# Reordering the Pool engine's early DMA queue: when the gate-bias rows and the adaLN weight quarters are issued, and the waits that go with them

A Trainium2 kernel in raw Bass, reviewed for correctness before it was run.

## The reference

~~~python
import math
import jax, jax.numpy as jnp
from jax import lax
import numpy as np
D_MODEL = 1024
BATCH = 1
SEQ = 512
DEPTH = 1
HEAD_DIM = 64
MIX_WIDTH = D_MODEL
DIFF_VDIM = 2 * HEAD_DIM
DIFF_HEADS = (MIX_WIDTH // 2) // DIFF_VDIM
SB_HEADS = (MIX_WIDTH // 2) // HEAD_DIM
DIFF_QK = DIFF_HEADS * 2 * HEAD_DIM
DIFF_V = DIFF_HEADS * DIFF_VDIM
SB_W = SB_HEADS * HEAD_DIM
IN_COLS = 2 * DIFF_QK + DIFF_V + 3 * SB_W
Q_BLOCK = 128
N_GROUPS = 4
EXPERTS_PER_GROUP = 8
TOP_K_IN_GROUP = 2
D_EXPERT = 256
N_MOD = 6
EPS = 1e-6
kernel_name = "hymba_diff_stickbreak_hmoe_block"
def rms_norm(x, g):
    xf = x.astype(jnp.float32)
    y = xf * lax.rsqrt(jnp.mean(xf * xf, axis=-1, keepdims=True) + EPS)
    return (y * g.astype(jnp.float32)).astype(x.dtype)
def modulate(h, shift, scale):
    return h * (1.0 + scale[:, None, :]) + shift[:, None, :]
def alibi_slopes(n_heads):
    return 2.0 ** (-8.0 * jnp.arange(1, n_heads + 1, dtype=jnp.float32) / n_heads)
def diff_attention(q, k, v, lam):
    B, H, _, S, d = q.shape
    nb = S // Q_BLOCK
    slopes = alibi_slopes(H)
    spos = jnp.arange(S)
    qb = q.reshape(B, H, 2, nb, Q_BLOCK, d).transpose(3, 0, 1, 2, 4, 5)
    def one_block(args):
        q_blk, i = args
        tpos = i * Q_BLOCK + jnp.arange(Q_BLOCK)
        dist = tpos[:, None] - spos[None, :]
        s = jnp.einsum('bhmqd,bhmkd->bhmqk', q_blk, k).astype(jnp.float32)
        bias = -slopes[:, None, None, None] * dist.astype(jnp.float32)
        s = jnp.where(dist >= 0, s + bias, -jnp.inf)
        p = jax.nn.softmax(s, axis=-1)
        a = p[:, :, 0] - lam * p[:, :, 1]
        return jnp.einsum('bhqk,bhkd->bhqd', a.astype(v.dtype), v)
    out = lax.map(one_block, (qb, jnp.arange(nb)))
    return out.transpose(1, 0, 3, 2, 4).reshape(B, S, H, v.shape[-1])
def stick_breaking_attention(q, k, v):
    B, H, S, d = q.shape
    nb = S // Q_BLOCK
    scale = 1.0 / math.sqrt(d)
    spos = jnp.arange(S)
    qb = q.reshape(B, H, nb, Q_BLOCK, d).transpose(2, 0, 1, 3, 4)
    def one_block(args):
        q_blk, i = args
        tpos = i * Q_BLOCK + jnp.arange(Q_BLOCK)
        mask = spos[None, :] < tpos[:, None]
        z = jnp.einsum('bhqd,bhkd->bhqk', q_blk, k).astype(jnp.float32) * scale
        log_beta = jax.nn.log_sigmoid(z)
        log_rem = jnp.where(mask, jax.nn.log_sigmoid(-z), 0.0)
        suffix = lax.cumsum(log_rem, axis=3, reverse=True) - log_rem
        a = jnp.where(mask, jnp.exp(log_beta + suffix), 0.0)
        return jnp.einsum('bhqk,bhkd->bhqd', a.astype(v.dtype), v)
    out = lax.map(one_block, (qb, jnp.arange(nb)))
    return out.transpose(1, 0, 3, 2, 4).reshape(B, S, H, d)
def hier_moe(h, w_group, b_group, w_erouter, b_expert, w1, w3, w2):
    B, S, D = h.shape
    ht = h.reshape(B * S, D)
    g_logits = (ht @ w_group + b_group).astype(jnp.float32)
    p_group = jax.nn.softmax(g_logits, axis=-1)
    _, g_sel = lax.top_k(g_logits, 1)
    gate_group = jnp.take_along_axis(p_group, g_sel, axis=-1)
    g_sel = g_sel[:, 0]
    e_all = (jnp.einsum('td,gde->tge', ht, w_erouter) + b_expert).astype(jnp.float32)
    e_logits = jnp.take_along_axis(e_all, g_sel[:, None, None], axis=1)[:, 0]
    top_vals, top_idx = lax.top_k(e_logits, TOP_K_IN_GROUP)
    top_w = jax.nn.softmax(top_vals, axis=-1)
    within = jnp.sum(jax.nn.one_hot(top_idx, EXPERTS_PER_GROUP, dtype=jnp.float32)
                     * top_w[..., None], axis=1)
    combine = (gate_group[:, :, None]
               * jax.nn.one_hot(g_sel, N_GROUPS, dtype=jnp.float32)[:, :, None]
               * within[:, None, :]).astype(ht.dtype)
    out = jnp.zeros_like(ht)
    for g in range(N_GROUPS):
        hg = jax.nn.silu(jnp.einsum('td,edf->tef', ht, w1[g])) * jnp.einsum('td,edf->tef', ht, w3[g])
        out = out + jnp.einsum('tef,efd->td', hg * combine[:, g, :, None], w2[g])
    return out.reshape(B, S, D)
def setup_inputs(seed: int = 0) -> dict:
    key = jax.random.key(seed)
    ks = jax.random.split(key, 24)
    f32 = jnp.float32
    L, D, d = DEPTH, D_MODEL, HEAD_DIM
    G, E, F = N_GROUPS, EXPERTS_PER_GROUP, D_EXPERT
    nrm = lambda k, shape, s: jax.random.normal(k, shape, f32) * s
    return {
        "x": nrm(ks[0], (BATCH, SEQ, D), 1.0),
        "c": nrm(ks[1], (BATCH, D), 1.0),
        "w_ada": nrm(ks[2], (L, D, N_MOD * D), 0.5 * D ** -0.5),
        "b_ada": nrm(ks[3], (L, N_MOD * D), 0.02),
        "g_attn": 1.0 + nrm(ks[4], (L, D), 0.05),
        "w_in": nrm(ks[5], (L, D, IN_COLS), D ** -0.5),
        "q_norm_g": 1.0 + nrm(ks[6], (L, d), 0.05),
        "k_norm_g": 1.0 + nrm(ks[7], (L, d), 0.05),
        "lambda_q1": nrm(ks[8], (L, d), 0.1),
        "lambda_k1": nrm(ks[9], (L, d), 0.1),
        "lambda_q2": nrm(ks[10], (L, d), 0.1),
        "lambda_k2": nrm(ks[11], (L, d), 0.1),
        "diff_out_g": 1.0 + nrm(ks[12], (L, DIFF_VDIM), 0.05),
        "sb_out_g": 1.0 + nrm(ks[13], (L, d), 0.05),
        "w_out": nrm(ks[14], (L, MIX_WIDTH, D), MIX_WIDTH ** -0.5),
        "g_ffn": 1.0 + nrm(ks[15], (L, D), 0.05),
        "w_group": nrm(ks[16], (L, D, G), D ** -0.5),
        "b_group": nrm(ks[17], (L, G), 0.01),
        "w_erouter": nrm(ks[18], (L, G, D, E), D ** -0.5),
        "b_expert": nrm(ks[19], (L, G, E), 0.01),
        "w1": nrm(ks[20], (L, G, E, D, F), D ** -0.5),
        "w3": nrm(ks[21], (L, G, E, D, F), D ** -0.5),
        "w2": nrm(ks[22], (L, G, E, F, D), F ** -0.5),
    }
def reference(x, c, w_ada, b_ada, g_attn, w_in, q_norm_g, k_norm_g,
              lambda_q1, lambda_k1, lambda_q2, lambda_k2, diff_out_g, sb_out_g,
              w_out, g_ffn, w_group, b_group, w_erouter, b_expert, w1, w3, w2):
    B, S, D = x.shape
    d = HEAD_DIM
    qk_scale = 1.0 / math.sqrt(d)
    for layer in range(DEPTH):
        lambda_init = 0.8 - 0.6 * math.exp(-0.3 * layer)
        mod = jax.nn.silu(c) @ w_ada[layer] + b_ada[layer]
        sh_a, sc_a, gt_a, sh_f, sc_f, gt_f = jnp.split(mod, N_MOD, axis=-1)
        h = modulate(rms_norm(x, g_attn[layer]), sh_a, sc_a)
        proj = h @ w_in[layer]
        cuts = np.cumsum([DIFF_QK, DIFF_QK, DIFF_V, SB_W, SB_W])
        dq, dk, dv, sq, sk, sv = jnp.split(proj, cuts.tolist(), axis=-1)
        dq = dq.reshape(B, S, DIFF_HEADS, 2, d).transpose(0, 2, 3, 1, 4)
        dk = dk.reshape(B, S, DIFF_HEADS, 2, d).transpose(0, 2, 3, 1, 4)
        dq = rms_norm(dq, q_norm_g[layer]) * qk_scale
        dk = rms_norm(dk, k_norm_g[layer])
        dv = dv.reshape(B, S, DIFF_HEADS, DIFF_VDIM).transpose(0, 2, 1, 3)
        lam = (jnp.exp(jnp.sum(lambda_q1[layer] * lambda_k1[layer]).astype(jnp.float32))
               - jnp.exp(jnp.sum(lambda_q2[layer] * lambda_k2[layer]).astype(jnp.float32))
               + lambda_init)
        a_out = diff_attention(dq, dk, dv, lam)
        a_out = rms_norm(a_out, diff_out_g[layer]) * (1.0 - lambda_init)
        a_out = a_out.reshape(B, S, DIFF_V)
        sq = sq.reshape(B, S, SB_HEADS, d).transpose(0, 2, 1, 3)
        sk = sk.reshape(B, S, SB_HEADS, d).transpose(0, 2, 1, 3)
        sv = sv.reshape(B, S, SB_HEADS, d).transpose(0, 2, 1, 3)
        b_out = stick_breaking_attention(sq, sk, sv)
        b_out = rms_norm(b_out, sb_out_g[layer]).reshape(B, S, SB_W)
        y = jnp.concatenate([a_out, b_out], axis=-1) @ w_out[layer]
        x = x + gt_a[:, None, :] * y
        h = modulate(rms_norm(x, g_ffn[layer]), sh_f, sc_f)
        y = hier_moe(h, w_group[layer], b_group[layer], w_erouter[layer], b_expert[layer],
                     w1[layer], w3[layer], w2[layer])
        x = x + gt_f[:, None, :] * y
    return x
_drawn_inputs = setup_inputs
def setup_inputs(seed=0):
    import zlib
    import numpy as np
    out = dict(_drawn_inputs(seed))
    spreads = {}
    factors = {'g_attn': 3.439,
     'q_norm_g': 6.832,
     'k_norm_g': 7.317,
     'lambda_q1': 4.368,
     'lambda_k1': 8.0,
     'lambda_q2': 8.0,
     'diff_out_g': 5.338,
     'sb_out_g': 4.548,
     'g_ffn': 3.164,
     'b_group': 8.0,
     'b_expert': 8.0}
    for name, (base, spread) in spreads.items():
        noise = np.random.default_rng([zlib.crc32(name.encode()), seed]).standard_normal(out[name].shape)
        drawn = base * np.exp(spread * noise) if base else spread * noise
        out[name] = __import__('jax').numpy.asarray(drawn.astype(out[name].dtype))
    for name, factor in factors.items():
        out[name] = (out[name] * factor).astype(out[name].dtype)
    return out
~~~

## The kernel before

This version passed the check below.

Parts that the change does not touch are left out, as marked.

~~~python
from contextlib import ExitStack
import concourse.bass as bass
from concourse import mybir
F32 = mybir.dt.float32
F32R = mybir.dt.float32r
BF16 = mybir.dt.bfloat16
I32 = mybir.dt.int32
ALU = mybir.AluOpType
ACT = mybir.ActivationFunctionType
X = mybir.AxisListType.X
P = 128
T = 512
D = 1024
NT = T // P
KD = D // P
HD = 64
DH = 4
SH = 8
G = 4
EG = 8
E = G * EG
F = 256
FC = F // P
NR = G + G * EG
C = 64
MAXOV = 2 * T // (C + 1)
NQ = E // 2
NQOV = (MAXOV + 1) // 2
NCOL = NQ + NQOV
R = 3
SKIP = 60000
EPS = 1e-6
LAMBDA_INIT = 0.2
ZOFF = {0: 0, 1: 512, 3: 896, 2: 1024}
ZCOLS = 1280
XT_BANK = (2, 3, 4, 5, 6, 7, 1, 2)
def plan_jobs():
# ... lines 38 to 49 left out
    order = head + [job for s in range(20) for job in ended[s]]
    return head, steps, ended, {j: n for n, j in enumerate(order)}
SHIFT_A, SCALE_A, GATE_A, SHIFT_F, SCALE_F, GATE_F = range(6)
DIFF_STEPS, STICK_0 = NT * DH + 2, NT * DH
STEPS = STICK_0 + SH + 5
def fin_step(f):
    return 4 * f + 5
def plan_transposes():
    order = []
    for s in range(STEPS):
        if 1 <= s <= NT * DH:
            order.append(("unit", s - 1))
        order += [("fin", f) for f in range(DH) if s == fin_step(f) + 2]
    return order, {w: n for n, w in enumerate(order)}
def plan_releases(job_no):
    freed, count = {}, [0, 0]
# ... lines 66 to 72 left out
def hymba_block(nc, x, c, w_ada, b_ada, g_attn, w_in, q_norm_g, k_norm_g, lambda_q1, lambda_k1,
# ... lines 74 to 79 left out
    xn_dram = nc.dram_tensor("xn_rows", (T, D), F32, kind="Internal").ap()
    y_dram = nc.dram_tensor("pair_rows", (2 * T, D), F32, kind="Internal").ap()
    with ExitStack() as ctx:
        def sb(name, shape, dt=F32):
            return ctx.enter_context(nc.sbuf_tensor(name, shape, dt))
# ... lines 85 to 90 left out
        def sem(name):
            return ctx.enter_context(nc.semaphore(name))
# ... lines 93 to 97 left out
        mixT = placed_sb("mixT", [P, KD, T])
        gates = sb("gates", [P, 2, D])
        alibi = sb("alibi", [P, DH, T])
        work = placed_sb("work", [P, 8192])
# ... lines 102 to 186 left out
        banks = ctx.enter_context(nc.psum_tensor("banks", [P, 8, 512], F32))
        zps = [banks[:, 3 * r:3 * r + 3, :].rearrange("p b k -> p (b k)") for r in range(2)]
        x_in = [sem(f"x_in{t}") for t in range(NT)]
        c_in, params_in, gate_bias_in = sem("c_in"), sem("params_in"), sem("gate_bias_in")
        wr_ready = sem("wr_ready")
        first_in = [sem(f"first_in{n}") for n in range(8)]
        mod_params_in = sem("mod_params_in")
        piece_in = [sem("piece_in0"), sem("piece_in1")]
        quarter_in = [sem("quarter_in0"), sem("quarter_in1")]
        scale_used = sem("scale_used")
        consts_ready, memset_ready = sem("consts_ready"), sem("memset_ready")
        silu_c, shift_used, ada_used = sem("silu_c"), sem("shift_used"), sem("ada_used")
# ... lines 199 to 243 left out
        w2_v = w2.rearrange("l g e (f p) n -> (l g e) p f n", p=P)
        b_cols_v = b_ada.rearrange("l (v p k) -> (l p) v k", v=6, k=KD)
        w2_dst = [s[2].rearrange("p (f n) -> p f n", f=FC) for s in slots]
        def piece(n):
            w = stage[:, n % 2, :].rearrange("p (k n) -> p k n", k=KD if n < 6 else 4)
            return w, piece_in[n % 2], 16 * (n // 2 + 1)
        def quarter(v, i):
            n = 4 * (v - 2) + i
# ... lines 252 to 255 left out
        scale_w = [stage[:, 2, :].rearrange("p (k n) -> p k n", k=4),
                   stage[:, 1, :].rearrange("p (k n) -> p k n", k=4)]
        def row(v):
            return v.rearrange("l n -> (l n)").partition_broadcast(P)
        wr_raw = wrA[:].rearrange("p k r -> p (k r)")
# ... lines 261 to 268 left out
        for g in range(G):
            params.append((wr_raw[:, KD * (G + g * EG):KD * (G + (g + 1) * EG)],
                           w_erouter[:, g].rearrange("l (p k) e -> (l p) (k e)", k=KD)))
        for n, v in enumerate((lambda_q1, lambda_k1, lambda_q2, lambda_k2)):
            params.append((lam_in[:, n, :], row(v)))
        for m in range(2):
            part = slice(m * HD, (m + 1) * HD)
# ... lines 276 to 278 left out
        N_PARAMS = len(params)
# ... lines 280 to 284 left out
        IN_LAST = {0: ("qk", 3), 1: ("qk", 7), 2: ("v", 3, 0), 3: ("sq", 3), 4: ("sk", 3), 5: ("v", 3, 1)}
        block = ctx.enter_context(nc.Block())
        @block.sync
        def _(sp):
# ... lines 289 to 297 left out
            for n in range(8):
                if n == 1:
                    for dst, src in params:
                        sp.dma_start(dst, src).then_inc(params_in, 16)
                    sp.wait_ge(scale_used, KD)
                if n >= 2:
                    sp.wait_ge(job_done, job_no[IN_LAST[n - 2]] + 1)
                dst, arrived, _ = piece(n)
                src = in_v[:, :, n * 512:(n + 1) * 512] if n < 6 else out_v[:, 4 * (n - 6):4 * (n - 6) + 4, :]
                sp.dma_start(dst, src).then_inc(arrived, 16)
            def load_expert(e, s):
                sp.dma_start(slots[s][0], w1_v[e]).then_inc(w1_in[s // 2], 16)
                sp.dma_start(slots[s][1], w3_v[e]).then_inc(w3_in[s // 2], 16)
                sp.dma_start(w2_dst[s], w2_v[e]).then_inc(w2_in[s // 2], 16)
            def load_pair(e0, e1, place, up_free, down_free):
                sp.wait_ge(h1_done, up_free)
                sp.dma_start(slots[2 * place][0], w1_v[e0]).then_inc(w1_in[place], 16)
                sp.dma_start(slots[2 * place + 1][0], w1_v[e1]).then_inc(w1_in[place], 16)
                sp.wait_ge(h_done, up_free)
                sp.dma_start(slots[2 * place][1], w3_v[e0]).then_inc(w3_in[place], 16)
                sp.dma_start(slots[2 * place + 1][1], w3_v[e1]).then_inc(w3_in[place], 16)
                sp.wait_ge(ye_done, down_free)
                sp.dma_start(w2_dst[2 * place], w2_v[e0]).then_inc(w2_in[place], 16)
                sp.dma_start(w2_dst[2 * place + 1], w2_v[e1]).then_inc(w2_in[place], 16)
            sp.wait_ge(job_done, job_no[("v", 3, 1)] + 1)
            sp.wait_ge(ada_used, 16)
            load_expert(0, 0)
            sp.wait_ge(spv_done, SH // 2)
            load_expert(1, 1)
            load_expert(2, 2)
            sp.wait_ge(max_ready, NT * DH)
            sp.dma_start(slots[5][0], w1_v[5]).then_inc(w1_in[2], 16)
            sp.dma_start(w2_dst[5], w2_v[5]).then_inc(w2_in[2], 16)
            sp.wait_ge(y_done, 2 * NT)
            load_expert(3, 3)
            load_expert(4, 4)
            sp.wait_ge(xnb_ready, NT)
            sp.wait_ge(xn_stored, 16 * NT)
            sp.dma_start(slots[5][1], w3_v[5]).then_inc(w3_in[2], 16)
            with sp.Fori(0, NQ // R - 1) as it:
                for n in range(R):
                    e = it * (2 * R) + 2 * (n + R)
                    load_pair(e, e + 1, n, it * R + (n + 1), it * R + (n + 1))
            for q in range(NQ // R * R, NQ):
                load_pair(2 * q, 2 * q + 1, q % R, q - R + 1, q - R + 1)
            sp.wait_ge(plan_ready, 1)
            nq = sp.value_load(plan[0:1, 2 * NQOV:2 * NQOV + 1], min_val=0, max_val=NQOV)
            with sp.If(nq > 0):
                with sp.Fori(0, nq) as m:
                    e0, e1 = (sp.value_load(plan[0:1, bass.ds(m * 2 + n, 1)], min_val=0, max_val=E - 1) for n in range(2))
                    load_pair(e0, e1, 1, m + NQ, m + NQ)
            sp.wait_ge(y_stored[1], 16 * (NQ // 2))
            sp.wait_ge(y_stored[0], nq * 16 + 16 * (NQ // 2))
            for t in range(NT):
                dst = fin_pair(t)
                sp.dma_start(dst, y_dram.rearrange("(k t p) n -> t p k n", k=2, p=P)[t]).then_inc(pairs_in[t], 16)
            for t in range(NT):
                sp.wait_ge(fin_c, t + 1)
                sp.dma_start(out_rows[:, t, :], xr[:, t, :]).then_inc(out_stored, 16)
            sp.wait_ge(out_stored, 16 * NT)
            sp.wait_ge(xn_stored, 16 * NT)
        @block.gpsimd
        def _(pool):
            chain = [0]
            def link(ins):
                chain[0] += 1
                ins.then_inc(pool_chain, 1)
                pool.wait_ge(pool_chain, chain[0])
            g = nc.gpsimd
            link(g.memset(consts[:, 0, :], 1.0))
            g.affine_select(out=ident, in_=ident, pattern=[[-1, P]], compare_op=ALU.is_equal, fill=0.0,
                            base=0, channel_multiplier=1).then_inc(consts_ready, 1)
            link(g.memset(negtri[:].bitcast(F32), -1.0))
            g.affine_select(out=negtri[:], in_=negtri[:].bitcast(F32), pattern=[[-1, P]], compare_op=ALU.is_ge, fill=0.0,
                            base=0, channel_multiplier=1).then_inc(consts_ready, 1)
            g.memset(negones[:].bitcast(F32), -1.0).then_inc(consts_ready, 1)
            link(g.memset(ident_bf, 1.0))
            g.affine_select(out=ident_bf, in_=ident_bf, pattern=[[-1, P]], compare_op=ALU.is_equal, fill=0.0,
                            base=0, channel_multiplier=1).then_inc(consts_ready, 1)
            link(g.memset(later_bf, -1e30))
            g.affine_select(out=later_bf, in_=later_bf, pattern=[[-1, P]], compare_op=ALU.is_ge, fill=0.0,
                            base=0, channel_multiplier=1).then_inc(consts_ready, 1)
            link(g.memset(tri_bf[:], 1.0))
            g.affine_select(out=tri_bf[:], in_=tri_bf[:], pattern=[[1, P]], compare_op=ALU.is_gt, fill=0.0,
                            base=0, channel_multiplier=-1).then_inc(consts_ready, 1)
            link(g.iota(ramp, pattern=[[-1, T]], base=3 * P, channel_multiplier=1))
            for h in range(DH):
                slope = 2.0 ** (-8.0 * (h + 1) / DH)
                link(g.tensor_scalar(alibi[:, h, :], ramp, -slope, None, ALU.mult))
                g.affine_select(out=alibi[:, h, :], in_=alibi[:, h, :], pattern=[[-1, T]], compare_op=ALU.is_ge,
                                fill=-1e30, base=3 * P, channel_multiplier=1).then_inc(alibi_ready, 1)
            link(g.iota(ints[:, 0:32], pattern=[[C, E]], base=0, channel_multiplier=0))
            g.tensor_copy(e64, ints[:, 0:32]).then_inc(memset_ready, 1)
            link(g.iota(ints[:, 32:32 + 2 * NQOV], pattern=[[1, 2 * NQOV]], base=0, channel_multiplier=0))
            g.tensor_copy(b_iota, ints[:, 32:32 + 2 * NQOV]).then_inc(memset_ready, 1)
            link(g.iota(ints[:, 72:80], pattern=[[-1, 8]], base=8, channel_multiplier=0))
            g.tensor_copy(rev, ints[:, 72:80]).then_inc(memset_ready, 1)
            link(g.iota(ints[:, 48:56], pattern=[[T, 2], [P, NT]], base=1, channel_multiplier=1))
            g.tensor_copy(pair_id, ints[:, 48:56]).then_inc(memset_ready, 1)
            for n, v in enumerate((GATE_A, GATE_F)):
                g.dma_start(gates[:, n, :], row(b_ada[:, v * D:(v + 1) * D])).then_inc(gate_bias_in, 16)
            for v in range(GATE_A, GATE_F + 1):
                for i in range(4):
                    n, dst, arrived, _ = quarter(v, i)
                    if n == 0:
                        pool.wait_ge(scale_used, KD // 2)
                    if n == 2:
                        for k in range(1, KD, 2):
                            pool.wait_ge(hT_hi_ready, k + 1)
                            g.tensor_tensor(hT_lo(k), hT[:, k, :], hT_hi[:, k, :].bitcast(F32),
                                            ALU.subtract).then_inc(hT_lo_pool, 1)
                        pool.wait_ge(params_in, 16 * N_PARAMS)
                        g.tensor_copy(wr[:, :, 0:G], wr_raw[:, 0:KD * G].rearrange("p (k g) -> p k g", g=G))
                        g.tensor_copy(wr[:, :, G:NR].rearrange("p k (g e) -> p g k e", g=G),
                                      wr_raw[:, KD * G:].rearrange("p (g k e) -> p g k e", g=G, k=KD)).then_inc(wr_ready, 1)
                    if n >= 2:
                        pool.wait_ge(ada_used, n - 1)
                    g.dma_start(dst, ada_v[:, 2 * i:2 * i + 2, v * D:(v + 1) * D]).then_inc(arrived, 16)
            for w in range(2 * NT - 1):
                pool.wait_ge(y_scaled, w + 1)
                xh = xr[:, w // 2, (w % 2) * 512:(w % 2) * 512 + 512]
                g.tensor_tensor(xh, xh, obuf[:, w % 2, :], ALU.add).then_inc(x2_ready, 1)
            link(g.iota(slot_int, pattern=[[1, P]], base=0, channel_multiplier=0))
            g.tensor_copy(slot_iota, slot_int).then_inc(memset_ready, 1)
            g.memset(rows, 0.0).then_inc(rows_zero, 1)
            pool.wait_ge(table_ready, 1)
            pool.wait_ge(xn_stored, 16 * NT)
            pool.wait_ge(rows_zero, 1)
            def gather(q, r):
                g.indirect_dma_start(rows[:, r, :], None, xn_dram,
                                     bass.IndirectOffsetOnAxis(ap=tables[:, 0, q:q + 1], axis=0),
                                     bounds_check=T - 1, oob_is_err=False).then_inc(rows_in[r], 16)
            def scatter(q, r):
                g.indirect_dma_start(y_dram, bass.IndirectOffsetOnAxis(ap=tables[:, 1, q:q + 1], axis=0),
                                     ysb[:, r, :], None,
                                     bounds_check=2 * T - 1, oob_is_err=False).then_inc(y_stored[r], 16)
            gather(0, 0)
            gather(1, 1)
            pool.wait_ge(eT_done, 1)
            gather(2, 0)
            for q in range(NQ):
                if q + 3 < NQ:
                    pool.wait_ge(eT_done, q + 2)
                    gather(q + 3, (q + 3) % 2)
                pool.wait_ge(ysb_ready, q + 1)
                scatter(q, q % 2)
            pool.wait_ge(plan_ready, 1)
            nq = pool.value_load(plan[0:1, 2 * NQOV:2 * NQOV + 1], min_val=0, max_val=NQOV)
            for m in range(NQOV):
                with pool.If(nq > m):
                    pool.wait_ge(y_stored[0], 16 * (NQ // 2 + m))
                    gather(NQ + m, 0)
                    pool.wait_ge(ysb_ready, NQ + m + 1)
                    scatter(NQ + m, 0)
        @block.scalar
        def _(act):
            chain = [0]
            def link(ins):
                chain[0] += 1
                ins.then_inc(act_chain, 1)
                act.wait_ge(act_chain, chain[0])
            a = nc.scalar
            act.dma_start(c_col, c.rearrange("b (p k) -> (b p) k", k=KD)).then_inc(c_in, 16)
            act.dma_start(b_col[:, 0:2, :], b_cols_v[:, SHIFT_A:SCALE_A + 1, :]).then_inc(mod_params_in, 16)
            act.dma_start(g_col[:, 0, :], g_attn.rearrange("l (p k) -> (l p) k", k=KD)).then_inc(mod_params_in, 16)
            act.wait_ge(c_in, 16)
            a.activation(cs, c_col, ACT.Silu).then_inc(silu_c, 1)
            a.preload_act_table_set("natural_log_exp_and_others")
            act.wait_ge(eps_ready, 1)
            for t in range(NT):
                act.wait_ge(x_in[t], 16)
                link(a.activation(hT_f[:, 0:D], xr[:, t, :], ACT.Square, accum_out=ssx[:, t:t + 1]))
                link(a.activation(rx[:, t:t + 1], ssx[:, t:t + 1], ACT.Ln, bias=eps, scale=1.0 / D))
                link(a.activation(rx[:, t:t + 1], rx[:, t:t + 1], ACT.Exp, scale=-0.5))
                a.activation(xn[:, t, :], xr[:, t, :], ACT.Copy, scale=rx[:, t:t + 1]).then_inc(xn_ready, 1)
            act.wait_ge(mod_a, 1)
            for k in range(KD):
                act.wait_ge(xT_done, k + 1)
                a.activation(hT[:, k, :], banks[:, XT_BANK[k], :], ACT.Identity,
                             bias=mod[:, 0, k:k + 1], scale=mod[:, 1, k:k + 1]).then_inc(hT_raw, 1)
            def w_round(n):
                raw, hi, _, arrived, value = split_chunk(n)
                act.wait_ge(arrived, value)
                if n >= 4:
                    act.wait_ge(job_done, n - 3)
                a.activation(hi, raw, ACT.Copy).then_inc(w_hi_ready, 1)
            w_round(1)
            w_round(2)
            act.wait_ge(lam_ready, 1)
            a.activation(lam[:, 2:4], lam[:, 0:2], ACT.Exp).then_inc(lam_exp, 1)
            def qk_evac(n):
                act.wait_ge(job_done, n + 1)
                if n >= 2:
                    act.wait_ge(norm_done, n - 1)
                src = banks[:, job_no[("qk", n)] % 2, :]
                a.activation(sqb[:, n % 2, :], src, ACT.Square).then_inc(sq_ready, 1)
                a.activation(qkT[:, n, :], src, ACT.Copy).then_inc(qk_raw, 1)
            def qk_rstd(n):
                act.wait_ge(norm_done, n + 1)
                if n >= 2:
                    act.wait_ge(qk_dve, n - 1)
                link(a.activation(rqk[:, n % 2, :], banks[:, 2 + n % 2, :], ACT.Ln, bias=eps, scale=1.0 / HD))
                a.activation(rqk[:, n % 2, :], rqk[:, n % 2, :], ACT.Exp, scale=-0.5).then_inc(rqk_ready, 1)
            def job_evac(job):
                n = job_no[job]
                src = banks[:, n % 2, :]
                if job[0] == "v":
                    act.wait_ge(job_done, n + 1)
                    a.activation(val[:, job[1], job[2] * 512:job[2] * 512 + 512], src, ACT.Copy).then_inc(bank_free[n % 2], 1)
                elif job[0] == "sq":
                    act.wait_ge(job_done, n + 1)
                    a.activation(qkT[:, 8 + job[1], :], src, ACT.Copy, scale=HD ** -0.5).then_inc(bank_free[n % 2], 1)
                elif job[0] == "sk":
                    act.wait_ge(job_done, n + 1)
# ... lines 512 to 620 left out
                with act.Fori(0, nq) as m:
                    gate_pair(m + (NQ + 1))
            for t in range(NT):
                act.wait_ge(pairs_in[t], 16)
                a.activation(fin_pair(t)[:, 1, :], fin_pair(t)[:, 1, :], ACT.Copy,
                             scale=wpair[:, 1, t:t + 1]).then_inc(fin_a, 1)
        @block.vector
        def _(dve):
            chain = [0]
            def link(ins):
                chain[0] += 1
                ins.then_inc(dve_chain, 1)
                dve.wait_ge(dve_chain, chain[0])
            v = nc.vector
            def accumulate(dst, src, k, first):
                s = cs[:, k:k + 1]
                if first:
                    return v.tensor_scalar(dst, src, s, None, ALU.mult)
                return v.scalar_tensor_tensor(out=dst, in0=src, scalar=s, in1=dst, op0=ALU.mult, op1=ALU.add)
            def first_sums(v, w, used):
                for k in range(KD):
                    if k % 2 == 0:
                        dve.wait_ge(first_in[4 * v + k // 2], 16)
                    accumulate(acc[:, v, :], w[k // 4][:, k % 4, :], k, k == 0).then_inc(used, 1)
                    dve.wait_ge(used, k + 1)
            v.memset(eps, EPS).then_inc(eps_ready, 1)
            v.memset(ones, 1.0).then_inc(consts_dve, 1)
            v.memset(ones_bf[:], 1.0).then_inc(consts_dve, 1)
            v.memset(zero32, 0.0).then_inc(consts_dve, 1)
            link(v.memset(halves, 0.0))
            v.memset(halves[0:HD, 0:HD], 1.0).then_inc(consts_dve, 1)
            v.memset(halves[HD:P, HD:P], 1.0).then_inc(consts_dve, 1)
            dve.wait_ge(silu_c, 1)
            first_sums(0, shift_w, shift_used)
            first_sums(1, scale_w, scale_used)
            def ada_quarter(vec, i):
                if i == 0 and vec in (2, 3):
                    dve.wait_ge(col_a, 1)
                if i == 0 and vec == 4:
                    dve.wait_ge(job_done, job_no[("gate", 0, 1)] + 1)
                if i == 0 and vec == 5:
                    dve.wait_ge(job_done, job_no[("col", 2)] + 1)
                n, src, arrived, value = quarter(vec, i)
                dve.wait_ge(arrived, value)
                link(accumulate(acc[:, vec % 2, :], src[:, 0, :], 2 * i, i == 0))
                accumulate(acc[:, vec % 2, :], src[:, 1, :], 2 * i + 1, False).then_inc(ada_used, 1)
                dve.wait_ge(ada_used, n + 1)
            dve.wait_ge(mod_params_in, 32)
            dve.wait_ge(col_a, 1)
            v.tensor_tensor(mod[:, 0, :], banks[:, 0, 0:8], b_col[:, 0, :], ALU.add)
            link(v.tensor_tensor(mod[:, 1, :], banks[:, 0, 8:16], b_col[:, 1, :], ALU.add))
            v.scalar_tensor_tensor(out=mod[:, 1, :], in0=mod[:, 1, :], scalar=1.0, in1=g_col[:, 0, :],
                                   op0=ALU.add, op1=ALU.mult).then_inc(mod_a, 1)
            dve.wait_ge(mod_a, 1)
            def w_rest(n):
                raw, hi, lo, _, _ = split_chunk(n)
                dve.wait_ge(w_hi_ready, n)
                v.tensor_tensor(lo, raw, hi.bitcast(F32), ALU.subtract).then_inc(w_split, 1)
            for k in range(KD):
                dve.wait_ge(hT_raw, k + 1)
                v.tensor_copy(hT_hi[:, k, :], hT[:, k, :]).then_inc(hT_hi_ready, 1)
                if k % 2 == 0:
                    dve.wait_ge(hT_hi_ready, k + 1)
                    v.tensor_tensor(hT_lo(k), hT[:, k, :], hT_hi[:, k, :].bitcast(F32),
                                    ALU.subtract).then_inc(hT_lo_dve, 1)
            w_rest(1)
            dve.wait_ge(params_in, 16 * N_PARAMS)
            for m in range(2):
                ins = v.tensor_tensor_reduce(out=work[:, 2048 + m * HD:2048 + (m + 1) * HD], in0=lam_in[:, 2 * m, :], in1=lam_in[:, 2 * m + 1, :],
                                             scale=1.0, scalar=0.0, op0=ALU.mult, op1=ALU.add,
                                             accum_out=lam[:, m:m + 1])
            ins.then_inc(lam_ready, 1)
            link(v.tensor_scalar(gqk[:, 0:1], gqk[:, 0:1], HD ** -0.5, None, ALU.mult))
            link(v.tensor_scalar(out_g[:, 0:1], out_g[:, 0:1], 1.0 - LAMBDA_INIT, None, ALU.mult))
            dve.wait_ge(lam_exp, 1)
            link(v.tensor_tensor(neglam, lam[:, 3:4], lam[:, 2:3], ALU.subtract))
            link(v.tensor_scalar(neglam, neglam, -LAMBDA_INIT, None, ALU.add))
            def qk_scale(n):
                dve.wait_ge(qk_raw, n + 1)
                dve.wait_ge(rqk_ready, n + 1)
                v.scalar_tensor_tensor(out=qkT[:, n, :], in0=qkT[:, n, :], scalar=gqk[:, n // 4:n // 4 + 1],
                                       in1=rqk[:, n % 2, :], op0=ALU.mult, op1=ALU.mult).then_inc(qk_dve, 1)
            for n in range(8):
                w_rest(n + 2)
                if n == 7:
                    w_rest(10)
                    w_rest(11)
                if n >= 1:
                    qk_scale(n - 1)
                ada_quarter(GATE_A + n // 4, n % 4)
            qk_scale(7)
            def job_evac(job):
                n = job_no[job]
                src = banks[:, n % 2, :]
                if job[0] == "gate":
                    dve.wait_ge(gate_bias_in, 32)
                    dve.wait_ge(job_done, n + 1)
                    dst = gates[:, job[1], job[2] * 512:job[2] * 512 + 512]
                    v.tensor_tensor(dst, src, dst, ALU.add).then_inc(bank_free[n % 2], 1)
                elif job[0] == "col":
                    dve.wait_ge(job_done, n + 1)
                    w = job[1]
                    v.tensor_tensor(mod[:, w, :], src[:, 0:8], b_col[:, w, :], ALU.add).then_inc(bank_free[n % 2], 1)
                    dve.wait_ge(bank_free[n % 2], freed[job][1])
                    if w == 3:
                        link(v.scalar_tensor_tensor(out=mod[:, 3, :], in0=mod[:, 3, :], scalar=1.0,
                                                    in1=g_col[:, 1, :], op0=ALU.add, op1=ALU.mult))
                        dve.wait_ge(wr_ready, 1)
                        v.tensor_tensor(wrA[:], wr[:], mod[:, 3, :].unsqueeze(2).to_broadcast([P, KD, NR]),
                                        ALU.mult).then_inc(wrA_ready, 1)
                elif job[0] == "shift_router":
                    dve.wait_ge(job_done, n + 1)
                    v.tensor_tensor(router_row[0:1, 1, :], src[0:1, 0:NR], router_row[0:1, 0, :],
                                    ALU.add).then_inc(bank_free[n % 2], 1)
            for job in head_jobs:
                job_evac(job)
            def max_unit(u):
                h, i = u // NT, u % NT
                if u == 0:
                    dve.wait_ge(alibi_ready, DH)
                dve.wait_ge(score_done, u + 1)
                W = (i + 1) * P
                if u >= 2:
                    dve.wait_ge(T_done, T_no[("unit", u - 2)] + 1)
                for m in range(2):
                    ins = v.tensor_tensor_reduce(out=prob[:, u % 2, m, 0:W], in0=banks[:, 2 + 2 * (u % 2) + m, 0:W],
                                                 in1=alibi[:, h, T - W:T], scale=1.0, scalar=-3e38,
                                                 op0=ALU.add, op1=ALU.max, accum_out=mx[:, u % 2, m:m + 1])
                link(ins)
                v.tensor_scalar(nmx[:, u % 2, :], mx[:, u % 2, :], -1.0, None, ALU.mult).then_inc(max_ready, 1)
            def combine_unit(u):
                i = u % NT
                W = (i + 1) * P
                dve.wait_ge(exp_ready, u + 1)
                link(v.reciprocal(rl[:, u % 2, :], lsum[:, u % 2, :]))
                link(v.tensor_scalar(rl[:, u % 2, 1:2], rl[:, u % 2, 1:2], neglam, None, ALU.mult))
                p0, p1 = prob[:, u % 2, 0, 0:W], prob[:, u % 2, 1, 0:W]
                link(v.tensor_scalar(p1, p1, rl[:, u % 2, 1:2], None, ALU.mult))
                v.scalar_tensor_tensor(out=p0, in0=p0, scalar=rl[:, u % 2, 0:1], in1=p1,
                                       op0=ALU.mult, op1=ALU.add).then_inc(prob_ready, 1)
            def out_sums(f):
                n = 4
                dve.wait_ge(pv_done, NT * (f + 1))
                o = obuf[:, f % 2, :]
                v.tensor_copy(o, banks[:, 7, :]).then_inc(o_copied, 1)
                dve.wait_ge(o_copied, f + 1)
                if f >= 2:
                    dve.wait_ge(T_done, T_no[("fin", f - 2)] + 1)
                sq = obuf[:, 2 + f % 2, :]
                link(v.tensor_tensor(sq, o, o, ALU.mult))
                v.tensor_reduce(sso[:, f % 2, 0:n], sq.rearrange("p (g w) -> p g w", g=n), X,
                                ALU.add).then_inc(o_sums, 1)
            def out_scale(f):
                n = 4
                dve.wait_ge(o_rstd, f + 1)
                w = 512 // n
                v.tensor_tensor(obuf[:, 2 + f % 2, :].rearrange("p (g w) -> p g w", g=n),
                                obuf[:, f % 2, :].rearrange("p (g w) -> p g w", g=n),
                                ro[:, f % 2, 0:n].unsqueeze(2).to_broadcast([P, n, w]), ALU.mult).then_inc(o_ready, 1)
            def softplus(n):
                dve.wait_ge(ln_ready, n + 1)
                link(v.scalar_tensor_tensor(out=soft[:, n % 2, :], in0=zps[n % 2][:, 0:ZCOLS], scalar=0.0,
                                            in1=soft[:, n % 2, :], op0=ALU.max, op1=ALU.add))
                if n == 0:
                    dve.wait_ge(T_done, T_no[("unit", NT * DH - 1)] + 1)
                elif n == 1:
                    dve.wait_ge(pv_done, NT * DH - 1)
                else:
                    dve.wait_ge(tri_done, n - 1)
                v.tensor_copy(soft_hi[:, n % 2, :], soft[:, n % 2, :]).then_inc(soft_hi_ready, 1)
                dve.wait_ge(soft_hi_ready, n + 1)
                v.tensor_tensor(soft_lo[:, n % 2, :], soft[:, n % 2, :], soft_hi[:, n % 2, :].bitcast(F32),
                                ALU.subtract).then_inc(soft_ready, 1)
            def stick_scale(p):
                dve.wait_ge(pair_rstd, p + 1)
                if p == 0:
                    dve.wait_ge(job_done, job_no[("gate", 1, 1)] + 1)
                v.scalar_tensor_tensor(out=mixT[:, DH + p, :], in0=banks[:, 7, :], scalar=out_g[:, 1:2],
                                       in1=obuf[:, 2 + p % 2, :], op0=ALU.mult, op1=ALU.mult).then_inc(pair_mix, 1)
            for s in range(STEPS):
                if 1 <= s < DIFF_STEPS:
                    for job in step_jobs.get(s - 1, ()):
                        job_evac(job)
                if 1 <= s <= NT * DH:
                    combine_unit(s - 1)
                if s < NT * DH:
                    max_unit(s)
                if s < 8:
                    ada_quarter(SCALE_F + s // 4, s % 4)
                for f in range(DH):
                    if s == fin_step(f):
# ... lines 812 to 824 left out
            for w in range(2 * NT):
# ... lines 826 to 828 left out
                else:
                    dve.wait_ge(pair_sums, SH // 2)
                v.tensor_tensor(obuf[:, w % 2, :], banks[:, w % 5, :], gates[:, 0, (w % 2) * 512:(w % 2) * 512 + 512],
                                ALU.mult).then_inc(y_scaled, 1)
                if w >= 4 and w < 2 * NT - 1:
# ... lines 834 to 966 left out
            def y_evac(n, r):
                dve.wait_ge(ye_done, n)
                v.tensor_tensor(ysb[:, r, :], banks[:, 4 + 2 * r:6 + 2 * r, :].rearrange("p b k -> p (b k)"),
                                gates[:, 1, :], ALU.mult).then_inc(ysb_ready, 1)
            dve.wait_ge(fT_done, NT)
            dve.wait_ge(xn_stored, 16 * NT)
# ... lines 973 to 1001 left out
        def _(pe):
# ... lines 1003 to 1021 left out
            column_sums(0, shift_used)
            column_sums(1, scale_used).then_inc(col_a, 1)
            pe.wait_ge(hT_raw, 1)
            for t in range(NT):
# ... lines 1026 to 1072 left out
            def run_split(job):
# ... lines 1074 to 1082 left out
                for k in range(KD):
# ... lines 1084 to 1087 left out
                    else:
                        part = slice(job[1] * P, (job[1] + 1) * P)
                        products = [(hT_hi[:, k, part], w_hi[:, k, :]), (hT_hi[:, k, part], lo[:, k, :]),
                                    (hT_lo(k)[:, part], w_hi[:, k, :])]
                    for m, (still, moving) in enumerate(products):
                        ins = mm(bank, still, moving, start=(k + m == 0), stop=(k == KD - 1 and m == 2))
                ins.then_inc(job_done, 1)
            for i, job in enumerate(head_jobs):
                if i == 0 or job[0] == "gate":
                    run(job)
# ... lines 1098 to 1101 left out
            def scores(u):
                h, i = u // NT, u % NT
                W = (i + 1) * P
# ... lines 1105 to 1145 left out
            def stick_scores(n):
# ... lines 1147 to 1155 left out
                for kb in (0, 1, 3, 2):
                    W = T - kb * P
# ... lines 1158 to 1164 left out
            def stick_sums(n):
                for part, ready in ((soft_hi, soft_hi_ready), (soft_lo, soft_ready)):
                    pe.wait_ge(ready, n + 1)
                    for kb in range(NT):
                        for j in range(kb, NT):
                            W = T - j * P
# ... lines 1171 to 1175 left out
            def stick_pv(p):
# ... lines 1177 to 1181 left out
                for kb in range(NT):
                    W = T - kb * P
# ... lines 1184 to 1351 left out
_INS = ["x", "c", "w_ada", "b_ada", "g_attn", "w_in", "q_norm_g", "k_norm_g", "lambda_q1", "lambda_k1",
        "lambda_q2", "lambda_k2", "diff_out_g", "sb_out_g", "w_out", "g_ffn", "w_group", "b_group",
        "w_erouter", "b_expert", "w1", "w3", "w2"]
def kernel(**inputs):
# ... lines 1356 to 1361 left out
    for name in _INS:
        a = _np.ascontiguousarray(inputs[name])
        arrays[f"in_{name}_dram"] = a
        args.append(nc.dram_tensor(f"in_{name}_dram", a.shape, _mybir.dt.from_np(a.dtype), kind="ExternalInput").ap())
    args.append(nc.dram_tensor("out_0_dram", (1, T, D), _mybir.dt.float32, kind="ExternalOutput").ap())
# ... lines 1367 to 1370 left out
~~~

## The change

The change takes non-urgent loads off the DMA rings at kernel start, so that the rows, the first modulation weights and the first w_in piece arrive sooner. The adaLN quarters now begin once the first w_in piece has landed, signalled by piece_in[0]. Each gate-bias row is loaded after the four weight quarters of its own vector instead of up front. The gate evacuation on the Vector engine then waits only for the bias row it adds.

~~~diff
--- before.py
+++ after.py
@@ -393,15 +393,13 @@
             link(g.iota(ints[:, 72:80], pattern=[[-1, 8]], base=8, channel_multiplier=0))
             g.tensor_copy(rev, ints[:, 72:80]).then_inc(memset_ready, 1)
             link(g.iota(ints[:, 48:56], pattern=[[T, 2], [P, NT]], base=1, channel_multiplier=1))
             g.tensor_copy(pair_id, ints[:, 48:56]).then_inc(memset_ready, 1)
-            for n, v in enumerate((GATE_A, GATE_F)):
-                g.dma_start(gates[:, n, :], row(b_ada[:, v * D:(v + 1) * D])).then_inc(gate_bias_in, 16)
             for v in range(GATE_A, GATE_F + 1):
                 for i in range(4):
                     n, dst, arrived, _ = quarter(v, i)
                     if n == 0:
-                        pool.wait_ge(scale_used, KD // 2)
+                        pool.wait_ge(piece_in[0], 16)
                     if n == 2:
                         for k in range(1, KD, 2):
                             pool.wait_ge(hT_hi_ready, k + 1)
                             g.tensor_tensor(hT_lo(k), hT[:, k, :], hT_hi[:, k, :].bitcast(F32),
@@ -412,8 +410,11 @@
                                       wr_raw[:, KD * G:].rearrange("p (g k e) -> p g k e", g=G, k=KD)).then_inc(wr_ready, 1)
                     if n >= 2:
                         pool.wait_ge(ada_used, n - 1)
                     g.dma_start(dst, ada_v[:, 2 * i:2 * i + 2, v * D:(v + 1) * D]).then_inc(arrived, 16)
+                for u, vec in enumerate((GATE_A, GATE_F)):
+                    if v == vec:
+                        g.dma_start(gates[:, u, :], row(b_ada[:, v * D:(v + 1) * D])).then_inc(gate_bias_in, 16)
             for w in range(2 * NT - 1):
                 pool.wait_ge(y_scaled, w + 1)
                 xh = xr[:, w // 2, (w % 2) * 512:(w % 2) * 512 + 512]
                 g.tensor_tensor(xh, xh, obuf[:, w % 2, :], ALU.add).then_inc(x2_ready, 1)
@@ -712,9 +713,9 @@
             def job_evac(job):
                 n = job_no[job]
                 src = banks[:, n % 2, :]
                 if job[0] == "gate":
-                    dve.wait_ge(gate_bias_in, 32)
+                    dve.wait_ge(gate_bias_in, 16 * (job[1] + 1))
                     dve.wait_ge(job_done, n + 1)
                     dst = gates[:, job[1], job[2] * 512:job[2] * 512 + 512]
                     v.tensor_tensor(dst, src, dst, ALU.add).then_inc(bank_free[n % 2], 1)
                 elif job[0] == "col":
~~~

## The check

The check is the build for the chip, then a run in the instruction-level simulator with its race detector on. The run must end, and the outputs must be finite and agree with the reference within bounds. The ways it can end:

A. it passes
B. a data race: two accesses to the same memory (SBUF, PSUM or DRAM) that nothing orders, a PSUM bank conflict among them
C. a semaphore race: a wait that different increments can meet, or an increment or clear that is not ordered with a wait and can change what the wait sees
D. deadlock or hang: instructions wait on each other for ever, whether the build finds the cycle, the simulator stops, or the run times out
E. NaN or inf turns up in an output or on the way
F. wrong values: finite, but they differ from the reference by more than the check allows
G. a read of memory that was never written or still holds another tile's data, or an access out of bounds
H. the build refuses the kernel: no space, an operand or instruction that the hardware rules do not allow, or a check of the builder such as low-precision accumulation
I. the chip stops the program with an error

## The review, before the run

**Staging buffer under the first quarters (highest risk).** `scale_w` is `[stage[:, 2, :]..., stage[:, 1, :]...]`. `first_sums(1, scale_w, scale_used)` reads `w[k // 4]`, so k = 0..3 read `stage[:, 2]` and each read increments `scale_used`.

Pieces use `stage[:, n % 2]`, so they occupy slots 0 and 1. A quarter is 2 x 1024 floats. The body of `quarter` is not shown, but the old wait `pool.wait_ge(scale_used, KD // 2)` equals 4, exactly the reads of `stage[:, 2]`. Quarters 0 and 1 therefore almost certainly fill the two halves of `stage[:, 2]`. Only n = 0 carries this wait, so it covers both.

The new wait is `pool.wait_ge(piece_in[0], 16)`, meaning that piece 0 has landed in `stage[:, 0]`. In the SP loop, n = 0 has no wait. `sp.wait_ge(scale_used, KD)` comes at n = 1, after piece 0 has been issued. Piece 0's completion therefore says nothing about the Vector reads of `stage[:, 2]`. Nothing Pool does earlier waits on the Vector engine; it only has its own `pool_chain` links.

One pair loses its order, and a second may:
- the Vector reads of `scale_w[0]` (k = 0..3) against the Pool DMA writes of quarters 0 and 1;
- the loads behind `first_in[4]` and `first_in[5]`, which fill `stage[:, 2]`, against the same DMA writes, unless SP queues those loads before piece 0.

If SP queues those loads before piece 0, queue order alone does not order them, but the full count of `piece_in[0]` covers them on every SDMA engine where piece 0 puts its increment. The Trainium skill's page "DMA: Bandwidth & Descriptors" says that two DMAs on one queue are not ordered in completion without a semaphore wait.

By time the overlap is probably small. About 2 MB of x, 8 MB of first weights and 2 MB of piece 0 should land near 30 us, while the k = 3 sum should end several microseconds earlier. Values may well come out right, but a detector that follows semaphores sees no edge.

The only escape is a wait in the hidden SP lines before piece 0 that proves those reads, such as one on `scale_used`. Slot 0 gives no reason for one. A hidden wait on `shift_used` would not cover the scale reads either.

**gate_bias_in.** It gets two DMAs of 16 each. The wait is now 16 for gate 0 and 32 for gate 1. The second DMA must not contribute to the first wait. It follows quarter 15, whose issue waits `ada_used >= 14`. The Vector engine reaches 14 at step s = 5, after `for job in head_jobs: job_evac(job)`. Gate jobs occur in the head, and GATE_A's is the one whose sums are complete by then. The wait for 16 thus precedes the second issue. Safe.

**gates buffer.** The bias DMA writes `gates[:, u, :]`, and `v.tensor_tensor(dst, src, dst, ALU.add)` reads it after the matching wait. The later scaling reads come after that add. Row and index agree: u = 0 is GATE_A, u = 1 is GATE_F. Safe.

**piece_in[0] as a wait target.** Pieces 0, 2, 4 and 6 increment it. Piece 2 is issued only after `job_done` of `IN_LAST[0]`, which consumes piece 0, so 16 can only come from piece 0. Safe.

**Deadlock.** Piece 0 needs nothing from the quarters. Bias A is issued after quarter 3, which needs `ada_used >= 2`. Bias F needs 14, which the Vector engine reaches without any gate 1 evacuation. Pool's later `y_scaled` loop comes after both. No cycle.

**Later quarters.** n >= 2 still wait `ada_used >= n - 1`, which protects the half reused from quarter n - 2. Unchanged and safe.

**Numerics, shapes, build.** No operand or dtype changes, and every byte read is still loaded first.

The place that deserves least trust is `pool.wait_ge(piece_in[0], 16)`: it replaced the only edge from the scale reads to the reuse of `stage[:, 2]`.

Chances: A 0.19, B 0.73, C 0.03, D 0.01, E 0.01, F 0.01, G 0.01, H 0.005, I 0.005.

Forecast: B

## The result

The version failed with a data race.

~~~text
RaceCondition: Single-core race (core 0)
WRITE(stage) without proper synchronization with prior op READ(stage) which is DVE instruction #16, but this WRITE is only synchronized with DVE instructions through #0. The current op is SDMA packets on SWDGE queue 0 (qPoolDynamic) engines 0,1,2,3,4,5,6,7,8,9,10,11,12,13,14,15 (#0 on engine 0).
Prior Instruction I-1199 : DVE TensorScalarPtr wait:S[first_in4]>=16 out=[dt.float32@mixT_set+3072:[[4096, 128], [1, 1024]]] in=[dt.float32@stage_set+8192:[[12288, 128], [1, 1024]], dt.float32@small_set+8:[[296, 128], [1, 1]]] op0=AluOpType.mult reverse0=False op1=AluOpType.bypass reverse1=False apply_transpose=False is_tensor_scalar_addr=False is_scalar_tensor_tensor=False is_tensor_tensor_scan=False negate_second_output=False  update:S[scale_used]++1
Current Instruction I-365 :  PL DMACopy wait:S[piece_in0]>=16 out=[dt.float32@stage_set+8192:[[12288, 128], [1024, 2], [1, 1024]]] in=[dt.float32@in_w_ada_dram_set+2048:[[49152, 128], [6144, 2], [1, 1024]]] queue=qPoolDynamic mode=Copy oob_is_err=True cce_op=AluOpType.bypass single_packet=False ant_dge_precooked=False  update:S[quarter_in0]+=16
~~~

## The repair

A later version passed the same check. Against the failing version:

~~~diff
--- before.py
+++ after.py
@@ -392,18 +392,19 @@
             g.tensor_copy(b_iota, ints[:, 32:32 + 2 * NQOV]).then_inc(memset_ready, 1)
             link(g.iota(ints[:, 72:80], pattern=[[-1, 8]], base=8, channel_multiplier=0))
             g.tensor_copy(rev, ints[:, 72:80]).then_inc(memset_ready, 1)
             link(g.iota(ints[:, 48:56], pattern=[[T, 2], [P, NT]], base=1, channel_multiplier=1))
             g.tensor_copy(pair_id, ints[:, 48:56]).then_inc(memset_ready, 1)
             for v in range(GATE_A, GATE_F + 1):
                 for i in range(4):
                     n, dst, arrived, _ = quarter(v, i)
                     if n == 0:
+                        pool.wait_ge(scale_used, KD // 2)
                         pool.wait_ge(piece_in[0], 16)
                     if n == 2:
                         for k in range(1, KD, 2):
                             pool.wait_ge(hT_hi_ready, k + 1)
                             g.tensor_tensor(hT_lo(k), hT[:, k, :], hT_hi[:, k, :].bitcast(F32),
                                             ALU.subtract).then_inc(hT_lo_pool, 1)
                         pool.wait_ge(params_in, 16 * N_PARAMS)
                         g.tensor_copy(wr[:, :, 0:G], wr_raw[:, 0:KD * G].rearrange("p (k g) -> p k g", g=G))
                         g.tensor_copy(wr[:, :, G:NR].rearrange("p k (g e) -> p g k e", g=G),
~~~

## Why

The lost order is between the Vector engine's scale sums and the first adaLN quarter, which reuses their buffer.

**The reader.** `scale_w` starts with `stage[:, 2, :]`, and `first_sums` reads `w[k // 4][:, k % 4, :]`. The sums k = 0..3 of `first_sums(1, scale_w, scale_used)` therefore read slot 2. The tool's read is the k = 0 sum:
- A row of `stage` is 12288 floats, three slots of 4096, so offset 8192 is the start of slot 2.
- It waits on `first_in4` and increments `scale_used`.
- Seven memsets and the eight sums of `first_sums(0, shift_w, shift_used)` come before it, so it is Vector instruction #16.

**The writer.** The current op updates `quarter_in0` and reads `w_ada` from column 2048 = 2 x 1024, which is `GATE_A` with i = 0. It is quarter 0. Its output starts at 8192 and covers 2 x 1024 floats, the region read by k = 0 and k = 1.

**The missing edge.** Before the change, Pool held this DMA behind `pool.wait_ge(scale_used, KD // 2)`, that is 4: the reads k = 0..3 had finished. The change put `pool.wait_ge(piece_in[0], 16)` in its place. That semaphore is raised by SP's load of piece 0 into slot 0. In the loop, SP takes no wait for n = 0; its wait on `scale_used` comes at n = 1, after piece 0 has been issued. The arrival of piece 0 thus implies nothing about the Vector engine, and the tool finds the DMA synchronized with it only "through #0".

**The repair.** It restores `pool.wait_ge(scale_used, KD // 2)` and keeps the `piece_in[0]` wait after it. The increments are attached to the reading instructions, so a count of 4 means the four reads are complete. This cures the race. It also orders the loads that filled the slot, because the Vector engine waits for `first_in[4]` and `first_in[5]` before those reads.

The kept `piece_in[0]` wait only delays the quarters; it has no part in the safety of slot 2. The moved bias DMAs and `16 * (job[1] + 1)` are the same in the failing and the passing version, so they neither cause nor cure the fault.

**Not settled.** The message shown names one pair, so it does not say whether quarter 1 was also unordered against k = 2 and 3, nor whether the loads behind `first_in[4]` and `first_in[5]` were unordered too. It lists the read as the prior op, and nothing shows that any value came out wrong.

## On a chip

The hazard is real on a chip: if piece 0 arrived before the scale sums had read slot 2, quarter 0 could overwrite weights still to be read, and the attention scale would then be wrong; nothing in the code would report it. This rests on the code and on the Trainium skill's page "Trainium Architecture — The Big Picture", by which engines are tied together only by semaphores. Whether the timing ever brings the two together is not shown; by the review's estimate the arrival order makes it improbable, not impossible.

## The review in hindsight

The review was right in letter and in cause. The deciding step was to ask what the removed wait had protected and then what the new one proves: "Piece 0's completion therefore says nothing about the Vector reads of `stage[:, 2]`." It inferred the place of quarters 0 and 1 from the old count of 4, and the tool's offset 8192 bears that out for quarter 0.

It also separated the expected time order from an order that a semaphore enforces, which kept the argument that piece 0 arrives late from counting as safety. Its clearance of the bias waits, of `piece_in[0]` as a target and of deadlock is consistent with the later version, which passes with those lines unchanged. The one escape it left open, a hidden wait before piece 0 that proves the scale reads, is ruled out by "through #0". The pair of earlier loads against the same DMA was named as a second order that may be lost; the run neither confirms nor refutes it.

## What to carry to other kernels

When a wait is replaced by another, list every buffer that the old wait released and find, for each, the chain of waits by which the new one still covers its readers. The arrival of a load issued by another engine proves that load and whatever its issuer had waited for before it; do not count on it for a third engine's reads without such a wait. A wait added to delay traffic should stand beside the wait that guards a reused buffer, not in its place. An event that usually comes later is not an ordering.
